# A change to a kernel

A Trainium2 kernel in Tile for eight cores. Each change is traced through the code before it is run; then its result is given, and at the end why.

## The inputs

From the reference program:

~~~python
D_MODEL = 1024
BATCH = 1
SEQ = 256
DEPTH = 2
MIX_W = D_MODEL
GROUP_W = MIX_W // 2
N_EVEN = (DEPTH + 1) // 2
N_ODD = DEPTH // 2
RMS_EPS = 1e-6
D_FF = 2816
HG_HEADS = 4
HG_DK = GROUP_W // HG_HEADS
HG_DV = GROUP_W // HG_HEADS
HG_CHUNK = 32
SC_CH = GROUP_W
CONV_W = 3
ML_HEADS = 4
ML_DH = GROUP_W // ML_HEADS
ML_CHUNK = 64
MB_HEADS = 4
MB_DH = GROUP_W // MB_HEADS
MB_BLOCK = 256
MB_TOPK = 3
MB_QCHUNK = 64
ROPE_THETA = 500000.0
ROPE_DIM = MB_DH // 4
AB_IN = 4 * GROUP_W + 3 * SC_CH
CD_IN = 4 * GROUP_W + 2 * ML_HEADS + 3 * GROUP_W
kernel_name = "hybrid_hgrn2_shortconv_mlstm_moba_macaron"
_drawn_inputs = setup_float32
def setup_float32(seed: int = 0) -> dict:
    key = jax.random.key(0)
    ks = jax.random.split(key, 17)
    def dense(k, shape, fan_in):
        return jax.random.normal(k, shape, jnp.float32) * fan_in ** -0.5
    def gain(k, shape):
        return 1.0 + 0.02 * jax.random.normal(k, shape, jnp.float32)
    gate_bias = jnp.stack([0.1 * jax.random.normal(ks[13], (N_ODD, ML_HEADS), jnp.float32),
                           jnp.linspace(3.0, 6.0, ML_HEADS, dtype=jnp.float32)[None, :]
                           + 0.1 * jax.random.normal(ks[14], (N_ODD, ML_HEADS), jnp.float32)], axis=1)
    return {
        "x": jax.random.normal(ks[0], (BATCH, SEQ, D_MODEL), jnp.float32),
        "ffn_norm": gain(ks[1], (DEPTH, 2, D_MODEL)),
        "ffn_w_in": dense(ks[2], (DEPTH, 2, D_MODEL, 2 * D_FF), D_MODEL),
        "ffn_w_out": dense(ks[3], (DEPTH, 2, D_FF, D_MODEL), D_FF),
        "mix_norm": gain(ks[4], (DEPTH, D_MODEL)),
        "ab_w_in": dense(ks[5], (N_EVEN, D_MODEL, AB_IN), D_MODEL),
        "ab_w_out": dense(ks[6], (N_EVEN, MIX_W, D_MODEL), MIX_W),
        "hgrn_lb_logits": 0.1 * jax.random.normal(ks[7], (DEPTH + 1, HG_HEADS * HG_DK), jnp.float32),
        "hgrn_out_norm": gain(ks[8], (N_EVEN, HG_HEADS, HG_DV)),
        "conv_w": dense(ks[9], (N_EVEN, CONV_W, SC_CH), CONV_W),
        "conv_b": 0.02 * jax.random.normal(ks[10], (N_EVEN, SC_CH), jnp.float32),
        "cd_w_in": dense(ks[11], (N_ODD, D_MODEL, CD_IN), D_MODEL),
        "cd_w_out": dense(ks[12], (N_ODD, MIX_W, D_MODEL), MIX_W),
        "mlstm_gate_bias": gate_bias,
        "mlstm_out_norm": gain(ks[15], (N_ODD, ML_HEADS, ML_DH)),
        "final_norm": gain(ks[16], (D_MODEL,)),
    }
def setup_float32(seed=0):
    import zlib
    import numpy as np
    out = dict(_drawn_inputs(seed))
    spreads = {}
    factors = {'ffn_norm': 3.174,
     'hgrn_lb_logits': 8.0,
     'hgrn_out_norm': 7.911,
     'conv_b': 4.3,
     'mlstm_out_norm': 8.0,
     'final_norm': 2.861}
    for name, (base, spread) in spreads.items():
        noise = np.random.default_rng([zlib.crc32(name.encode()), seed]).standard_normal(out[name].shape)
        drawn = base * np.exp(spread * noise) if base else spread * noise
        out[name] = jnp.asarray(drawn.astype(out[name].dtype))
    for name, factor in factors.items():
        out[name] = (out[name] * factor).astype(out[name].dtype)
    return out
def setup_inputs():
    return {k: jnp.asarray(v).astype(jnp.bfloat16) for k, v in setup_float32(0).items()}
~~~

## The kernel

This version passes the check below. Parts that the changes do not touch are left out, as marked.

~~~python
import math
import numpy as np
import concourse.bass as bass
from concourse import mybir
BF = mybir.dt.bfloat16
F32 = mybir.dt.float32
I32 = mybir.dt.int32
U8 = mybir.dt.uint8
ALU = mybir.AluOpType
ACT = mybir.ActivationFunctionType
AX = mybir.AxisListType
D = 1024
FF = 2816
FS = FF // 8
EPS = 1e-6
# ... lines 16 to 19 left out
def _np_bf16(a):
    import ml_dtypes
    return np.ascontiguousarray(a).astype(ml_dtypes.bfloat16)
def _bc(ap, n, axis):
    u = ap.unsqueeze(axis)
    shape = list(u.shape)
    shape[axis] = n
    return u.to_broadcast(shape) if hasattr(u, "to_broadcast") else u.broadcast_to(shape)
class K:
    pass
def kernel(tc, ins, outs):
# ... lines 31 to 50 stand in the diff
        tc.sbuf_pool(name="work", bufs=2) as sp,
        tc.psum_pool(name="ps", bufs=8) as psp,
    ):
        def psum(dtype=F32, cols=512):
            return psp.tile([128, cols], dtype, name="ps", tag="ps")
        jj, ii = np.meshgrid(np.arange(128), np.arange(128), indexing="ij")
        ident_np = np.eye(128, dtype=np.float32)
        sel_np = (np.arange(128)[:, None] % 16 == np.arange(16)[None, :]).astype(np.float32)
        perm = np.zeros((128, 128), np.float32)
# ... lines 60 to 67 stand in the diff
        sin = np.sin(ang).T.astype(np.float32)
        cs_np = np.concatenate([np.concatenate([cos, cos], 0), np.concatenate([sin, sin], 0)], axis=1)
        maskbig = np.where(jj <= ii, 0.0, 1e9).astype(np.float32)
        cf_np = np.concatenate([ident_np, maskbig], axis=1)
        causal_np = (jj <= ii).astype(np.uint8)
        cb_d = nc.inline_tensor(_np_bf16(cb_np), name="cbf")
# ... lines 74 to 94 stand in the diff
            wo = wp.tile([128, 3, D], BF, name=f"wo{l}{s}")
            src = ffn_w_in[l, s, :, :].rearrange("(c p) n -> p c n", p=128)
            ops = []
            for c0 in range(0, 8, step):
                for g in range(2):
                    ops.append((0.273 * step, lambda c0=c0, g=g: nc.sync.dma_start(
                        out=win[:, c0:c0 + step, g, :], in_=src[:, c0:c0 + step, bass.ds(pid * FS + g * FF, FS)])))
            for m in range(3):
                M = 128 if m < 2 else 96
                ops.append((0.75, lambda m=m, M=M: nc.sync.dma_start(out=wo[0:M, m, :], in_=ffn_w_out[l, s, m * 128:m * 128 + M, :])))
            return (win, wo), ops
        def col_loads(dst, w, spec):
            src = w[0, :, :].rearrange("(c p) n -> p c n", p=128)
            return [(n / 128 * 1.456, lambda d0=d0, s0=s0, n=n: nc.sync.dma_start(out=dst[:, :, d0:d0 + n], in_=src[:, :, bass.ds(s0, n)]))
                    for d0, s0, n in spec]
        def out_loads(dst, w):
            return [(0.38, lambda i=i: nc.sync.dma_start(out=dst[i * 64:(i + 1) * 64, :], in_=w[0, bass.ds(pid * 64 + i * 512, 64), :]))
                    for i in range(2)]
        W = {}
        queue = []
# ... lines 115 to 140 stand in the diff
        queue += o
        W[(1, 0)], o = ffn_loads(1, 0)
        queue += o
        wcd = wp.tile([128, 8, 768], BF, name="wcd")
        wg8 = wp.tile([128, 8, 8], BF, name="wg8")
        queue.append((0.5, lambda: nc.sync.dma_start(out=wg8[:], in_=ins["cd_w_in"][0, :, 2048:2056].rearrange("(c p) n -> p c n", p=128))))
        queue.append((0.1, lambda: nc.sync.dma_start(
            out=gb[:, 64:128], in_=ins["mlstm_out_norm"][0, bass.ds(hd, 1), bass.ds(par * 64, 64)].to_broadcast([128, 64]))))
        for g in range(2):
# ... lines 150 to 155 stand in the diff
            (640, pid * 64 + 3080, 64), (704, pid * 64 + 1536, 64),
            (0, hd * 128, 128), (128, hd * 128 + 512, 128)])
        wcdo = wp.tile([128, D], BF, name="wcdo")
# ... lines 159 to 164 stand in the diff
            if not queue:
                return
            credit[0] += us
            if credit[0] < queue[0][0] * 0.5:
                return
            gate = nc.gpsimd.memset(gate_t[0:1, 0:1], 0.0)
            while queue and credit[0] >= queue[0][0] * 0.5:
                d, f = queue.pop(0)
                credit[0] -= d
                tc.add_manual_dep(f().ins, gate.ins.name, mybir.DependencyInfo(mybir.DependencyClass.Sync, mybir.DependencyReason.DATA),
                                  reason="pace the weight loads")
        zer = pp.tile([128, 128], F32, name="zer")
        nc.vector.memset(zer[:], 0.0)
        epsc = pp.tile([128, 1], F32, name="epsc")
        nc.vector.memset(epsc[:], EPS)
        mhalf = pp.tile([128, 1], F32, name="mhalf")
        nc.vector.memset(mhalf[:], -0.5)
        attn_sb = [pp.tile([128, 128], BF, name=f"attn{h}") for h in range(2)]
        ktil = [pp.tile([128, 5, 128], BF, name=f"ktil{h}") for h in range(2)]
        vml = [pp.tile([128, 129], BF, name=f"vml{h}") for h in range(2)]
        zbuf = pp.tile([128, 258], F32, name="zbuf")
# ... lines 186 to 189 left out
        nc.gpsimd.memset(zbuf[:, 0:2], 0.0)
        NB = 6
        ND = 2
        rsb = [[pp.tile([128, D], BF, name=f"rs{b}{h}") for h in range(2)] for b in range(ND)]
        hTb = [[pp.tile([128, 8, 8, 16], BF, name=f"hT{b}{h}") for h in range(2)] for b in range(ND)]
        Rb = [[pp.tile([128, 8, 16], F32, name=f"R{b}{h}") for h in range(2)] for b in range(ND)]
        shared = [t[:] for grp in (rsb, hTb, Rb) for row in grp for t in row]
        rsb, hTb, Rb = rsb * 3, hTb * 3, Rb * 3
        with tc.collective(replica_groups=GROUPS, shared_outs=shared, sems=36) as cc:
            sem_it = iter(cc.sems)
            def bcast(dst, src, **kw):
                s = next(sem_it)
# ... lines 202 to 243 stand in the diff
                    nc.tensor.transpose(pt[:, c * 32:(c + 1) * 32], xown[:, c * 128:(c + 1) * 128], ident[0:32, 0:32])
                for h in range(2):
                    xr = pp.tile([128, 8, 16], F32, name=f"x0{h}")
                    nc.vector.tensor_copy(xr[:], pt[:, 0:256].rearrange("p (c t) -> p c t", c=8)[:, :, h * 16:(h + 1) * 16])
                    xres[h] = xr
            def send_partial(b, h, po):
                part = sp.tile([128, D], BF, name="part")
                nc.scalar.copy(part[:, 0:512], po[0][:])
                nc.vector.tensor_copy(part[:, 512:1024], po[1][:])
                bcast(rsb[b][h][:], part[:], rearrange="R (S t) c -> S (R t) c")
            def ffn_block(b, h, w, scale, gain):
# ... lines 255 to 258 left out
                def mm(m, ps, cs_, gs=(0, 1), o=0):
                    M = sizes[m]
                    for g in gs:
                        for c in cs_:
                            nc.tensor.matmul(ps[0:M, o + g * 128:o + (g + 1) * 128], win[:, c, g, m * 128:m * 128 + M], hT[h][c],
                                             start=(c == 0), stop=(c == 7))
                def act(m, ps, pu=None):
                    M = sizes[m]
                    sgs[m] = sp.tile([128, 128], BF, name="sg")
                    if R[h] is None:
                        nc.scalar.activation(sgs[m][0:M, :], ps[0:M, 0:128], ACT.Silu)
                        gus[m] = (pu or ps)[0:M, 128:256]
                    else:
                        gu = sp.tile([128, 2, 128], F32, name="gu")
                        nc.vector.tensor_tensor(gu[0:M], ps[0:M, 0:256].rearrange("p (g t) -> p g t", g=2), _bc(R[h][0:M, :], 2, 1), ALU.mult)
                        nc.scalar.activation(sgs[m][0:M, :], gu[0:M, 0, :], ACT.Silu)
                        gus[m] = gu[0:M, 1, :]
                def hmul(m):
                    M = sizes[m]
                    nc.vector.tensor_tensor(hid[0:M, m, :], sgs[m][0:M, :], gus[m], ALU.mult)
                if b == 0 and h == 0:
                    pss = [(psum(), psum()) for _ in range(3)]
                    for c0 in range(0, 8, 2):
# ... lines 282 to 287 stand in the diff
                            hmul(m - 1)
                    yield "i"
                else:
                    for m in range(3):
                        ps = psum()
                        mm(m, ps, range(8))
                        act(m, ps)
                        if m:
                            hmul(m - 1)
                        yield f"i{m}"
                hmul(2)
                po = [psum(), psum()]
# ... lines 300 to 304 left out
                yield "o"
                yield from norm_block(b, h, scale, gain)
            def norm_block(b, h, scale, gain):
                ps = psum()
                for c in range(8):
                    nc.tensor.matmul(ps[:, c * 16:(c + 1) * 16], rsb[b][h][:, c * 128:(c + 1) * 128], sel, start=True, stop=True)
                xn = pp.tile([128, 8, 16], F32, name=f"x{b + 1}{h}")
                nc.vector.scalar_tensor_tensor(xn[:].rearrange("p c t -> p (c t)"), ps[:, 0:128], scale,
                                               xres[h][:].rearrange("p c t -> p (c t)"), ALU.mult, ALU.add)
                xg = sp.tile([128, 8, 16], BF, name="xg")
                nc.vector.tensor_tensor(xg[:], xn[:], _bc(gain, 16, 2), ALU.mult)
                bcast(hTb[b][h][:], xg[:], repeat="R p c t -> S p R c t")
                sq = sp.tile([128, 8, 16], BF, name="sq")
                nc.scalar.activation(sq[:], xn[:], ACT.Square)
                xres[h] = xn
# ... lines 320 to 346 stand in the diff
                rc = sp.tile([128, 1], F32, name="rcol")
                nc.vector.tensor_tensor_reduce(out=junk[:], in0=R[h], in1=identf, scale=1.0, scalar=0.0,
                                               op0=ALU.mult, op1=ALU.add, accum_out=rc[:])
                return rc
# ... lines 351 to 359 stand in the diff
            def mix_out(b, h, y, yT, rows, wo):
                pt = psum(BF, 1024)
                nc.tensor.transpose(pt[:, 0:128], y[:], ident)
                nc.vector.tensor_copy(yT[0:rows, :], pt[0:rows, 0:128])
                po = [psum(), psum()]
                for n in range(2):
                    nc.tensor.matmul(po[n][:], yT[:], wo[:, n * 512:(n + 1) * 512], start=True, stop=True)
                send_partial(b, h, po)
            S_sb = pp.tile([128, 128], BF, name="S_sb")
            def mixer_ab(b, h, scale, gain):
# ... lines 370 to 391 stand in the diff
                    nc.vector.tensor_tensor_scan(P[:, s], f[:, s], zer[:, s], 1.0, ALU.mult, ALU.add)
                Ri = sp.tile([128, 128], F32, name="Ri")
                nc.vector.reciprocal(Ri[:], P[:])
                qd = sp.tile([128, 128], BF, name="qd")
                nc.vector.tensor_tensor(qd[:], q[:], P[:], ALU.mult)
                kt = ktil[h]
                flat = kt[:].rearrange("p a b -> p (a b)")
                diag = flat[:, 0:640].rearrange("p (i r) -> p i r", r=160)[:, :, 0:32]
                nc.vector.tensor_tensor(diag, k[:].rearrange("p (i r) -> p i r", r=32), Ri[:].rearrange("p (i r) -> p i r", r=32), ALU.mult)
                v = sp.tile([128, 128], BF, name="vhg")
                nc.scalar.activation(v[:], pig[:, 0:128], ACT.Copy, scale=rc[:])
                gs = sp.tile([128, 64], F32, name="gs")
                nc.scalar.activation(gs[:], pig[:, 128:192], ACT.Silu, scale=rc[:])
                yield "c1"
                pa = psum()
                nc.tensor.matmul(pa[:, 0:32], kt[:, 0, :], qd[:, 0:32], start=True, stop=True)
                for I in range(1, 5 if h == 0 else 4):
                    nc.vector.tensor_scalar(kt[:, I, 0:I * 32], kt[:, I - 1, 0:I * 32], P[:, I * 32 - 1:I * 32], None, ALU.mult)
                    if I < 4:
                        nc.tensor.matmul(pa[:, I * 32:(I + 1) * 32], kt[:, I, :], qd[:, I * 32:(I + 1) * 32], start=True, stop=True)
                po = psum()
                if h == 1:
                    Pf = sp.tile([128, 128], F32, name="Pf")
                    nc.vector.tensor_tensor_scan(Pf[:], f[:], zer[:], 1.0, ALU.mult, ALU.add)
                    qS = sp.tile([128, 128], BF, name="qS")
                    nc.vector.tensor_tensor(qS[:], q[:], Pf[:], ALU.mult)
                    nc.tensor.matmul(po[:, 0:128], qS[:], S_sb[:], start=True, stop=False)
                nc.vector.copy_predicated(attn_sb[h][:], cau[:], pa[:, 0:128])
                nc.tensor.matmul(po[:, 0:128], attn_sb[h][:], v[:], start=(h == 0), stop=True)
                yield "c2"
                ucb = sp.tile([128, 2, 128], F32, name="ucb")
                nc.vector.tensor_tensor(ucb[:], pcv[:, 0:256].rearrange("p (g t) -> p g t", g=2), _bc(R[h], 2, 1), ALU.mult)
                z = zbuf[64:128, 2 + h * 128:2 + h * 128 + 128]
# ... lines 425 to 435 stand in the diff
                nc.vector.tensor_tensor(gsg[:], gs[:], gbf[:, 0:64], ALU.mult)
                yield "cv"
                jk = sp.tile([128, 128], F32, name="jk")
                ss = sp.tile([128, 4], F32, name="ssm")
                nc.scalar.activation(jk[:], po[:, 0:128], ACT.Square, scale=1.0 / math.sqrt(128.0), accum_out=ss[:, 0:1])
                nc.gpsimd.tensor_scalar(ss[:, 1:2], ss[:, 0:1], EPS, None, ALU.add)
                nc.gpsimd.tensor_tensor(ss[:, 2:3], ss[:, 1:2], mhalf[:], ALU.pow)
                y = sp.tile([128, 128], BF, name="y")
                nc.gpsimd.memset(y[:, 64:128], 0.0)
                nc.vector.scalar_tensor_tensor(y[:, 0:64], po[:, 0:64], ss[:, 2:3], gsg[:], ALU.mult, ALU.mult)
                yield "n"
                mix_out(b, h, y, yT, 64, wabo)
                yield "o"
                if h == 0:
                    ptk = psum(BF, 1024)
                    nc.tensor.transpose(ptk[:, 0:128], kt[:, 4, :], ident)
                    kE = sp.tile([128, 128], BF, name="kE")
                    nc.scalar.copy(kE[:], ptk[:, 0:128])
                    pS = psum()
                    nc.tensor.matmul(pS[:, 0:128], kE[:], v[:], start=True, stop=True)
                    nc.scalar.copy(S_sb[:], pS[:, 0:128])
                    yield "st"
                yield from norm_block(b, h, scale, gain)
            kqm = [pp.tile([128, 2, 128], BF, name=f"kqm{h}") for h in range(2)]
            kqb = [pp.tile([128, 2, 128], BF, name=f"kqb{h}") for h in range(2)]
            vmb = [pp.tile([128, 64], BF, name=f"vmb{h}") for h in range(2)]
            gat = [pp.tile([128, 7, 128], F32, name=f"gat{h}") for h in range(2)]
            acol = [pp.tile([128, 4], F32, name=f"acol{h}") for h in range(2)]
            wgr = pp.tile([128, 8, 2, 128], BF, name="wgr")
            SC = 128.0 ** -0.5
            def prep_cd():
                nc.vector.tensor_copy(gbf[:, 64:130], gb[:, 64:130])
                ghd = nc.gpsimd.partition_id() // 2
                for g in range(2):
                    nc.gpsimd.tensor_copy(wgr[:, :, g, :], wg8[:, :, bass.ds(ghd + g * 4, 1)].to_broadcast([128, 8, 128]))
            def mixer_cd(b, h, scale, gain):
                pg, pm, pb, pv = psum(), psum(), psum(), psum()
                for g in (1, 0):
                    for c in range(8):
# ... lines 475 to 480 stand in the diff
                ax = sp.tile([128, 128], F32, name="ax")
                nc.scalar.activation(ax[:], G[:, 1, :], ACT.Abs, bias=bf_)
                ex = sp.tile([128, 128], F32, name="ex")
                nc.scalar.activation(ex[:], ax[:], ACT.Exp, scale=-1.0)
                lx = sp.tile([128, 128], F32, name="lx")
# ... lines 486 to 501 stand in the diff
                nc.vector.tensor_tensor(t2[:], pr[0:32, 0:256].rearrange("p (g t) -> p g t", g=2), _bc(sinT[:, h * 128:(h + 1) * 128], 2, 1), ALU.mult)
                nc.vector.tensor_tensor(kb[0:32], t1[:], t2[:], ALU.add)
                yield "p3"
                nc.vector.tensor_tensor(G[:, 2, :], mn[:], lx[:], ALU.subtract)
                prevB = 0.0 if h == 0 else gat[0][:, 3, 127:128]
                prevM = 0.0 if h == 0 else gat[0][:, 5, 127:128]
                nc.vector.tensor_tensor_scan(G[:, 3, :], G[:, 2, :], zer[:], prevB, ALU.add, ALU.add)
                nc.vector.scalar_tensor_tensor(G[:, 4, :], G[:, 0, :], bi, G[:, 3, :], ALU.add, ALU.subtract)
                nc.vector.tensor_tensor_scan(G[:, 5, :], G[:, 4, :], G[:, 4, :], prevM, ALU.max, ALU.max)
                nc.vector.tensor_tensor(G[:, 6, :], G[:, 3, :], G[:, 5, :], ALU.add)
                jk = sp.tile([128, 128], F32, name="junkd")
                nc.vector.tensor_tensor_reduce(out=jk[:], in0=G[:, 4, :], in1=identf, scale=1.0, scalar=0.0,
                                               op0=ALU.mult, op1=ALU.add, accum_out=acol[h][:, 0:1])
                jk2 = sp.tile([128, 128], F32, name="junkd")
                nc.vector.tensor_tensor_reduce(out=jk2[:], in0=G[:, 6, :], in1=identf, scale=1.0, scalar=0.0,
                                               op0=ALU.mult, op1=ALU.add, accum_out=acol[h][:, 1:2])
                em = sp.tile([128, 1], F32, name="em")
                nc.scalar.activation(em[:], acol[h][:, 1:2], ACT.Exp, scale=-1.0)
                yield "g"
                psS = psum()
# ... lines 522 to 525 left out
                nc.tensor.matmul(psS[:, o0:o0 + 128], ident, mneg, start=False, stop=True)
                nk = (h + 1) * 128
                mx = sp.tile([128, 4], F32, name="mx")
                nc.vector.reduce_max(mx[:, 0:1], psS[:, 0:nk], axis=AX.X, negate=True)
                nc.vector.tensor_scalar(mx[:, 1:2], mx[:, 0:1], SC, None, ALU.mult)
                Pm = sp.tile([128, 256], BF, name="Pm")
                nc.scalar.activation(Pm[:, 0:nk], psS[:, 0:nk], ACT.Exp, scale=SC, bias=mx[:, 1:2], accum_out=mx[:, 2:3])
                km = kqm[h]
                nc.vector.scalar_tensor_tensor(km[:, 0, :], pm[:, 0:128], SC, R[h], ALU.mult, ALU.mult)
                nc.vector.tensor_tensor(km[:, 1, :], pm[:, 128:256], R[h], ALU.mult)
                nc.scalar.activation(vml[h][:, 0:128], pv[:, 0:128], ACT.Copy, scale=rc[:])
                nc.scalar.activation(vmb[h][:], pv[:, 128:192], ACT.Copy, scale=rc[:])
                oc = sp.tile([128, 64], F32, name="oc")
                nc.vector.tensor_scalar(oc[:], pv[:, 192:256], rc[:], -80.0, ALU.mult, ALU.max)
                so = sp.tile([128, 3, 64], F32, name="so")
                nc.scalar.activation(so[:, 0, :], oc[:], ACT.Exp, scale=-1.0)
                nc.scalar.activation(so[:, 1, :], so[:, 0, :], ACT.Ln, bias=1.0)
                nc.scalar.activation(so[:, 2, :], so[:, 1, :], ACT.Exp, scale=-1.0)
                sgo = sp.tile([128, 64], F32, name="sgo")
                nc.gpsimd.tensor_tensor(sgo[:], so[:, 2, :], gbf[:, 64:128], ALU.mult)
                yield "m1"
                psm = psum()
                for j in range(h + 1):
                    nc.tensor.matmul(psm[:, j * 128:(j + 1) * 128], kqm[j][:, 1, :], km[:, 0, :], start=True, stop=True)
                ptp = psum(BF, 1024)
                for j in range(h + 1):
                    nc.tensor.transpose(ptp[:, j * 128:(j + 1) * 128], Pm[:, j * 128:(j + 1) * 128], ident)
                dds = []
                for j in range(h + 1):
# ... lines 555 to 559 left out
                    dds.append(dd)
                Es = []
                for j in range(h + 1):
                    E = sp.tile([128, 128], F32, name="E")
                    nc.scalar.activation(E[:], dds[j][:], ACT.Exp, scale=-1.0)
                    Es.append(E)
# ... lines 566 to 568 left out
                pn = psum()
# ... lines 570 to 573 left out
                pob = psum()
# ... lines 575 to 578 left out
                yield "m2"
                dn = sp.tile([128, 8], F32, name="dn")
                jk3 = sp.tile([128, 128], F32, name="jk")
                nc.scalar.activation(jk3[:], pn[:, 0:128], ACT.Square, scale=1.0 / math.sqrt(128.0), accum_out=dn[:, 4:5])
# ... lines 583 to 586 left out
                nc.vector.scalar_tensor_tensor(dn[:, 5:6], dn[:, 3:4], EPS, dn[:, 4:5], ALU.mult, ALU.add)
                nc.gpsimd.tensor_tensor(dn[:, 6:7], dn[:, 5:6], mhalf[:], ALU.pow)
                nc.vector.scalar_tensor_tensor(y[:, 0:64], pn[:, 0:64], dn[:, 6:7], sgo[:], ALU.mult, ALU.mult)
                yield "x"
                yT = sp.tile([128, 128], BF, name="yT")
                mix_out(b, h, y, yT, 128, wcdo)
                yield "o"
                yield from norm_block(b, h, scale, gain)
            def final(h):
                rc = rcol(h)
                pt = psum(BF, 1024)
                hc = sp.tile([128, 8, 8, 16], BF, name="hc")
                nc.vector.tensor_copy(hc[:], hTb[5][h][:].rearrange("p r c t -> p c r t"))
                for c in range(8):
                    nc.tensor.transpose(pt[:, c * 128:(c + 1) * 128], hc[:, c, :, :].rearrange("p r t -> p (r t)"), ident)
                ot = sp.tile([128, D], BF, name="ot", tag="big")
                nc.scalar.activation(ot[:, 0:512], pt[:, 0:512], ACT.Copy, scale=rc[:])
# ... lines 604 to 620 stand in the diff
                yield from final(h)
# ... lines 622 to 628 stand in the diff
                    assert got == what, (tok, got)
            for c in chains.values():
                assert next(c, None) is None
            assert not queue
~~~

## The check

Each version is built for the chip and then run in the instruction-level simulator with its race detector on. The run must end, and the outputs must be finite and agree with the reference within bounds. A version can fail by a data race, a semaphore race, a deadlock, NaN or inf, wrong values, a read of memory that it has not written, or a refusal by the build. The simulator fills memory that was never written with NaN and refuses most reads of bytes that still belong to an earlier tile. Tile gives a tile its slot at its first write; tiles of one tag take their slots in the order in which the code first writes them, while other ready work may be reordered; a deadlock over slots is found when the kernel is built. The race detector takes semaphore waits and drains, with what follows from them, as order. Queue order serves between TensorE's matmuls and transposes, except in the row-tile case below; on another engine it does not order a compute instruction's write after an earlier compute instruction's read, whatever the distance. It also counts as data races, when nothing orders them, two engines on one PSUM bank and 32-partition quadrant, reads included; two matmuls from different row tiles of one tiling mode into one bank and quadrant; and two Pool instructions in which different Q7 cores both read or both write the same 16 partitions, the cores being counted from each operand's start partition. A wait on an engine's compute instruction covers its earlier compute instructions. Most reads of SBUF or PSUM bytes last written under another tensor's name are refused, padding included.

## Change 1, to the kernel above

~~~diff
--- before.py
+++ after.py
@@ -31,20 +31,17 @@
     with tc.manual_schedule():
         _kernel(tc, ins, outs)
 SCRIPT = """
-A.n0 A.i L.3 B.n0 B.i0 A.o L.1.5 B.i1 B.i2 A.s L.1.5 B.o L.1.5 A.r L.0.7
-A.p1 A.p2 B.s L.1.5 B.r L.0.7 A.c1 B.p1 B.p2 A.c2 A.cv A.n A.o L.2.2 A.st B.c1 B.c2 A.s L.1.5 A.r L.0.7 B.cv B.n B.o L.2.2
-A.i0 A.i1 B.s L.1.5 A.i2 B.r L.0.7 A.o L.2.2 B.i0 B.i1 A.s L.1.5 B.i2 A.r L.0.7 B.o L.2.2
-A.i0 A.i1 B.s L.1.5 A.i2 B.r L.0.7 A.o L.2.2 B.i0 B.i1 A.s L.1.5 B.i2 A.r L.0.7 B.o L.2.2
-A.p1 A.p2 A.p3 B.s L.1.5 B.r L.0.7 A.g A.m1 B.p1 B.p2 B.p3 A.m2 A.x A.o L.2.2 B.g B.m1 A.s L.1.5 A.r L.0.7 B.m2 B.x B.o L.2.2
-A.i0 A.i1 B.s A.i2 B.r A.o L.20 B.i0 B.i1 A.s B.i2 A.r B.o
+X.warm A.n0 A.ia B.n0 A.i L.1.5 B.i0 A.o L.1.5 X.own X.late B.i1 B.i2 A.s L.1.5 B.o L.1.5 A.r L.1.5
+A.pa A.pb B.s L.1.5 A.pd A.c1 B.r L.0.7 B.pa A.c2 B.pb A.cv A.n B.pd B.c1 A.o L.1.5 A.st B.c2 B.cv A.s L.1.5 B.n A.r L.1.5 A.i0 B.o L.1.5
+A.i1 B.s L.1.5 A.i2 B.r L.0.7 A.o L.1.5 B.i0 B.i1 A.s L.1.5 B.i2 A.r L.0.7 B.o L.1.5
+A.i0 A.i1 B.s L.1.5 A.i2 B.r L.0.7 A.o L.1.5 B.i0 X.cd B.i1 A.s L.1.5 B.i2 A.r L.0.7 B.o L.1.5 X.lnexp
+A.pa A.pb B.s L.1.5 A.pd B.r L.0.7 A.p3 A.g A.m1 B.pa A.m2 B.pb A.x B.pd A.o L.1.5 B.p3 B.g B.m1 A.s L.1.5 B.m2 A.r L.1.5 B.x X.silu A.i0 B.o L.1.5
+A.i1 B.s A.i2 B.r A.o L.20 B.i0 B.i1 A.s B.i2 A.r B.o
 A.f B.s B.r B.f
 """
 def _kernel(tc, ins, outs):
     nc = tc.nc
     out = outs[0]
-    pid = nc.partition_id()
-    hd = pid // 2
-    par = pid % 2
     with (
         tc.sbuf_pool(name="wts", bufs=1) as wp,
         tc.sbuf_pool(name="per", bufs=1) as pp,
@@ -60,8 +57,11 @@
         for p in range(16):
             perm[p + 16, p] = -1.0
             perm[p, p + 16] = 1.0
+        eps_np = np.zeros((128, 16), np.float32)
+        eps_np[0] = _np_bf16(np.float32(EPS * D)).astype(np.float32)
+        eps_np[1] = np.float32(EPS * D) - eps_np[0]
         maskneg = np.where(ii <= jj, 0.0, -1e30).astype(np.float32)
-        cb_np = np.concatenate([ident_np, sel_np, perm, maskneg, np.full((128, 128), 1.0 / D, np.float32)], axis=1)
+        cb_np = np.concatenate([ident_np, sel_np, perm, maskneg, np.full((128, 128), 1.0 / D, np.float32), eps_np], axis=1)
         inv = np.float32(500000.0) ** (-np.arange(16, dtype=np.float32) * np.float32(2.0) / np.float32(32))
         ang = np.arange(256, dtype=np.float32)[:, None] * inv[None, :]
         cos = np.cos(ang).T.astype(np.float32)
@@ -74,21 +74,32 @@
         cs_d = nc.inline_tensor(cs_np, name="csn")
         cf_d = nc.inline_tensor(cf_np, name="cff")
         cu_d = nc.inline_tensor(causal_np, name="cau")
-        cb = pp.tile([128, 528], BF, name="cb")
+        cb = pp.tile([128, 544], BF, name="cb")
         ident, sel = cb[:, 0:128], cb[:, 128:144]
         permT, mneg, ones_d = cb[:, 144:272], cb[:, 272:400], cb[:, 400:528]
+        epsr = cb[:, 528:544]
         cs = pp.tile([32, 512], F32, name="cs")
         cosT, sinT = cs[:, 0:256], cs[:, 256:512]
         cf = pp.tile([128, 256], F32, name="cf")
         identf, mbig = cf[:, 0:128], cf[:, 128:256]
         cau = pp.tile([128, 128], U8, name="cau")
         x = ins["x"]
-        stg = pp.tile([128, 128], BF, name="stg")
-        nc.vector.memset(stg[:], 0.0)
         xin = [pp.tile([128, D], BF, name=f"xin{h}") for h in range(2)]
         nc.sync.dma_start(out=xin[0][:], in_=x[0, 0:128, :])
         nc.scalar.dma_start(out=cb[:], in_=cb_d[:, :])
-        nc.sync.dma_start(out=stg[0:32, :], in_=ins["ffn_norm"][:, :, :].rearrange("l s (c p) -> (l s c) p", p=128))
+        stg = pp.tile([56, 128], BF, name="stg")
+        stl = pp.tile([7, 128], BF, name="stl")
+        nc.scalar.dma_start(out=stg[0:32, :], in_=ins["ffn_norm"][:, :, :].rearrange("l s (c p) -> (l s c) p", p=128))
+        nc.scalar.dma_start(out=stg[32:48, :], in_=ins["mix_norm"][:, :].rearrange("l (c p) -> (l c) p", p=128))
+        nc.scalar.dma_start(out=stg[48:56, :], in_=ins["final_norm"][:].rearrange("(c p) -> c p", p=128))
+        nc.vector.memset(stl[:], 0.0)
+        apid = nc.scalar.partition_id()
+        nc.scalar.dma_start(out=stl[0:3, :], in_=ins["hgrn_lb_logits"][:, bass.ds((apid // 2) * 128, 128)])
+        nc.scalar.dma_start(out=stl[3:6, 64:128], in_=ins["conv_w"][0, :, bass.ds(apid * 64, 64)])
+        nc.scalar.dma_start(out=stl[6:7, 64:128], in_=ins["conv_b"][:, bass.ds(apid * 64, 64)])
+        pid = nc.sync.partition_id()
+        hd = pid // 2
+        par = pid % 2
         ffn_w_in, ffn_w_out = ins["ffn_w_in"], ins["ffn_w_out"]
         def ffn_loads(l, s, step=4):
             win = wp.tile([128, 8, 2, FS], BF, name=f"win{l}{s}")
@@ -115,26 +126,21 @@
         W[(0, 0)], ops0 = ffn_loads(0, 0, 2)
         for _, f in ops0[:4]:
             f()
-        nc.scalar.dma_start(out=xin[1][:], in_=x[0, 128:256, :])
+        nc.sync.dma_start(out=xin[1][:], in_=x[0, 128:256, :])
         for _, f in ops0[4:]:
             f()
-        nc.sync.dma_start(out=stg[32:48, :], in_=ins["mix_norm"][:, :].rearrange("l (c p) -> (l c) p", p=128))
-        nc.sync.dma_start(out=stg[48:56, :], in_=ins["final_norm"][:].rearrange("(c p) -> c p", p=128))
-        nc.sync.dma_start(out=stg[56:59, :], in_=ins["hgrn_lb_logits"][:, bass.ds(hd * 128, 128)])
-        nc.sync.dma_start(out=stg[59:62, 64:128], in_=ins["conv_w"][0, :, bass.ds(pid * 64, 64)])
-        nc.sync.dma_start(out=stg[62:63, 64:128], in_=ins["conv_b"][:, bass.ds(pid * 64, 64)])
         xown = pp.tile([32, D], BF, name="xown")
         for h in range(2):
             nc.sync.dma_start(out=xown[h * 16:(h + 1) * 16, :], in_=x[0, bass.ds(pid * 16 + h * 128, 16), :])
         gb = pp.tile([128, 130], BF, name="gb")
         nc.sync.dma_start(out=gb[:, 0:64], in_=ins["hgrn_out_norm"][0, bass.ds(hd, 1), bass.ds(par * 64, 64)].to_broadcast([128, 64]))
-        nc.scalar.dma_start(out=cau[:], in_=cu_d[:, :])
-        nc.scalar.dma_start(out=cf[:], in_=cf_d[:, :])
         wab = wp.tile([128, 8, 640], BF, name="wab")
         queue += col_loads(wab, ins["ab_w_in"], [
             (128, hd * 128 + 512, 128), (0, hd * 128, 128),
             (448, pid * 64 + 1024, 64), (512, hd * 128 + (1 - par) * 64 + 1024, 64), (576, pid * 64 + 1536, 64),
             (256, pid * 64 + 3072, 64), (320, pid * 64 + 2560, 64), (384, pid * 64 + 2048, 64)])
+        queue.insert(2, (0.36, lambda: nc.sync.dma_start(out=cf[:, 0:128], in_=cf_d[:, 0:128])))
+        queue.insert(3, (0.1, lambda: nc.sync.dma_start(out=cau[:], in_=cu_d[:, :])))
         wabo = wp.tile([128, D], BF, name="wabo")
         queue += out_loads(wabo, ins["ab_w_out"])
         W[(0, 1)], o = ffn_loads(0, 1)
@@ -150,6 +156,7 @@
             queue.append((0.06, lambda g=g: nc.sync.dma_start(
                 out=gb[:, 128 + g:129 + g], in_=ins["mlstm_gate_bias"][0, g:g + 1, bass.ds(hd, 1)].to_broadcast([128, 1]))))
         queue.append((0.2, lambda: nc.sync.dma_start(out=cs[:], in_=cs_d[:, :])))
+        queue.append((0.36, lambda: nc.sync.dma_start(out=cf[:, 128:256], in_=cf_d[:, 128:256])))
         queue += col_loads(wcd, ins["cd_w_in"], [
             (256, hd * 128 + 2056, 128), (384, hd * 128 + 2568, 128),
             (512, pid * 64 + 1024, 64), (576, hd * 128 + (1 - par) * 64 + 1024, 64),
@@ -159,6 +166,8 @@
         queue += out_loads(wcdo, ins["cd_w_out"])
         W[(1, 1)], o = ffn_loads(1, 1)
         queue += o
+        warm_t = pp.tile([128, 128], BF, name="warm_t")
+        nc.vector.memset(warm_t[:], 0.0)
         gate_t = pp.tile([1, 8], F32, name="gate_t")
         credit = [0.0]
         def release(us):
@@ -202,42 +211,49 @@
                 inc = cc.remote_dma_broadcast_einops(dst, src, remote_sem=s, **kw)
                 cc.wait_inc(s, inc, acquire=[dst])
             gcol = pp.tile([128, 64], F32, name="gcol")
-            def gain_columns(cols=slice(0, 32)):
+            gcl = pp.tile([128, 8], F32, name="gcl")
+            def gain_columns():
                 pt = psum(BF, 1024)
-                nc.tensor.transpose(pt[:, 0:128], stg[:], ident)
-                nc.vector.tensor_copy(gcol[:, cols], pt[:, cols])
+                nc.tensor.transpose(pt[:, 0:56], stg[:], ident[0:56, 0:56])
+                nc.vector.tensor_copy(gcol[:, 0:56], pt[:, 0:56])
+                pt = psum(BF, 1024)
+                nc.tensor.transpose(pt[:, 0:7], stl[:], ident[0:7, 0:7])
+                nc.vector.tensor_copy(gcl[:, 0:7], pt[:, 0:7])
+                nc.vector.reduce_max(lbx[:, 0:1], gcl[:, 0:3], axis=AX.X, negate=True)
             def gains(idx):
                 return gcol[:, idx * 8:(idx + 1) * 8]
             gbf = pp.tile([128, 130], F32, name="gbf")
             lbx = pp.tile([128, 16], F32, name="lbx")
             def late_consts():
-                gain_columns(slice(32, 64))
-                L = gcol[:, 56:59]
-                nc.vector.reduce_max(lbx[:, 0:1], L, axis=AX.X, negate=True)
-                nc.scalar.activation(lbx[:, 1:4], L, ACT.Exp, bias=lbx[:, 0:1], accum_out=lbx[:, 4:5])
                 nc.vector.reciprocal(lbx[:, 5:6], lbx[:, 4:5])
                 nc.vector.tensor_tensor(lbx[:, 6:7], lbx[:, 1:2], lbx[:, 5:6], ALU.mult)
                 nc.vector.tensor_scalar(lbx[:, 7:8], lbx[:, 6:7], -0.5, 0.5, ALU.mult, ALU.add)
                 nc.vector.tensor_scalar(lbx[:, 8:9], lbx[:, 6:7], 0.5, 0.5, ALU.mult, ALU.add)
                 nc.vector.tensor_scalar(lbx[:, 9:10], lbx[:, 7:8], -1.0, None, ALU.mult)
-                nc.vector.tensor_copy(lbx[:, 10:11], lbx[:, 7:8])
                 nc.vector.tensor_copy(gbf[:, 0:64], gb[:, 0:64])
             hT, R, xres = [None, None], [None, None], [None, None]
+            sq0 = [pp.tile([128, 4], F32, name=f"ss0{h}") for h in range(2)]
+            junk0 = [sp.tile([128, D], BF, name=f"junk0{h}", tag="big") for h in range(2)]
+            def initial_stats():
+                nc.scalar.activation(junk0[0][:], xin[0][:], ACT.Square, scale=1.0 / 32.0, accum_out=sq0[0][:, 0:1])
+                nc.scalar.activation(junk0[1][:], xin[1][:], ACT.Square, scale=1.0 / 32.0, accum_out=sq0[1][:, 0:1])
+                gain_columns()
+                nc.scalar.activation(lbx[:, 1:4], gcl[:, 0:3], ACT.Exp, bias=lbx[:, 0:1], accum_out=lbx[:, 4:5])
+                nc.scalar.preload_act_table_set("silu_and_others")
             def initial(h):
-                ss = sp.tile([128, 4], F32, name="ss0")
-                junk = sp.tile([128, D], BF, name="junk0", tag="big")
-                nc.scalar.activation(junk[:], xin[h][:], ACT.Square, scale=1.0 / 32.0, accum_out=ss[:, 0:1])
+                ss, junk = sq0[h], junk0[h]
                 nc.gpsimd.tensor_scalar(ss[:, 1:2], ss[:, 0:1], EPS, None, ALU.add)
                 nc.gpsimd.tensor_tensor(ss[:, 2:3], ss[:, 1:2], mhalf[:], ALU.pow)
                 nc.vector.tensor_scalar(junk[:], xin[h][:], ss[:, 2:3], None, ALU.mult)
                 pt = psum(BF, 1024)
                 for c in range(8):
                     nc.tensor.transpose(pt[:, c * 128:(c + 1) * 128], junk[:, c * 128:(c + 1) * 128], ident)
-                if h == 0:
-                    gain_columns()
-                h0 = pp.tile([128, 8, 128], BF, name=f"h0{h}")
-                nc.vector.tensor_tensor(h0[:], pt[:].rearrange("p (c t) -> p c t", c=8), _bc(gains(0), 128, 2), ALU.mult)
-                hT[h] = [h0[:, c, :] for c in range(8)]
+                hT[h] = []
+                for c0 in range(0, 8, 2):
+                    h0 = pp.tile([128, 2, 128], BF, name=f"h0{h}{c0}")
+                    nc.vector.tensor_tensor(h0[:], pt[:, c0 * 128:c0 * 128 + 256].rearrange("p (c t) -> p c t", c=2),
+                                            _bc(gains(0)[:, c0:c0 + 2], 128, 2), ALU.mult)
+                    hT[h] += [h0[:, 0, :], h0[:, 1, :]]
             def own_rows():
                 pt = psum(BF, 1024)
                 for c in range(8):
@@ -282,6 +298,8 @@
                         for m in range(3):
                             for g in range(2):
                                 mm(m, pss[m][g], range(c0, c0 + 2), (g,))
+                        if c0 == 2:
+                            yield "ia"
                     for m in range(3):
                         act(m, *pss[m])
                         if m:
@@ -320,27 +338,36 @@
                 hT[h] = [hTb[b][h][:, :, c, :] for c in range(8)]
                 yield "s"
                 pv = psum()
+                nc.tensor.matmul(pv[:, 0:16], ones_d, epsr, start=True, stop=False)
                 for c in range(8):
-                    nc.tensor.matmul(pv[:, 0:16], ones_d, sq[:, c, :], start=(c == 0), stop=(c == 7))
-                v = sp.tile([128, 16], F32, name="v")
-                nc.vector.tensor_scalar(v[:], pv[:, 0:16], EPS, None, ALU.add)
-                r = rsqrt_newton(v, 16)
+                    nc.tensor.matmul(pv[:, 0:16], ones_d, sq[:, c, :], start=False, stop=(c == 7))
+                r = rsqrt(pv[:, 0:16], (b, h) in ((0, 1), (3, 1)))
                 bcast(Rb[b][h][:], r[:], repeat="R p t -> S p R t")
                 R[h] = Rb[b][h][:].rearrange("p r t -> p (r t)")
                 yield "r"
-            def rsqrt_newton(v, n):
-                r = sp.tile([128, n], F32, name="nr0")
-                nc.vector.tensor_scalar(r[:].bitcast(I32), v[:].bitcast(I32), -0.5, float(0x5F3759DF), ALU.mult, ALU.add)
-                for it in range(2):
-                    a = sp.tile([128, n], F32, name="nra")
-                    nc.gpsimd.tensor_tensor(a[:], r[:], r[:], ALU.mult)
-                    bb = sp.tile([128, n], F32, name="nrb")
-                    nc.gpsimd.tensor_tensor(bb[:], a[:], v[:], ALU.mult)
-                    cc_ = sp.tile([128, n], F32, name="nrc")
-                    nc.gpsimd.tensor_scalar(cc_[:], bb[:], -0.5, 1.5, ALU.mult, ALU.add)
-                    r2 = sp.tile([128, n], F32, name=f"nr{it + 1}")
-                    nc.gpsimd.tensor_tensor(r2[:], cc_[:], r[:], ALU.mult)
-                    r = r2
+            def rsqrt(v, on_pool):
+                n = 16
+                r0 = sp.tile([128, n], F32, name="nr0")
+                nc.vector.tensor_scalar(r0[:].bitcast(I32), v.bitcast(I32), -0.5, float(0x5F3759DF), ALU.mult, ALU.add)
+                K0, K1, K2 = 0.6127941085140428, -2.0433116606707884, 1.876612925211116
+                a = sp.tile([128, n], F32, name="nra")
+                u = sp.tile([128, n], F32, name="nru")
+                w = sp.tile([128, n], F32, name="nrw")
+                r = sp.tile([128, n], F32, name="nr1")
+                if on_pool:
+                    vs = sp.tile([128, n], F32, name="nrv")
+                    nc.vector.tensor_scalar(vs[:], v, K0, None, ALU.mult)
+                    nc.gpsimd.tensor_tensor(a[:], r0[:], r0[:], ALU.mult)
+                    nc.gpsimd.tensor_tensor(u[:], a[:], vs[:], ALU.mult)
+                    nc.gpsimd.tensor_scalar(w[:], u[:], K1, None, ALU.add)
+                    nc.gpsimd.tensor_tensor(a[:], w[:], u[:], ALU.mult)
+                    nc.gpsimd.tensor_scalar(w[:], a[:], K2, None, ALU.add)
+                    nc.gpsimd.tensor_tensor(r[:], w[:], r0[:], ALU.mult)
+                else:
+                    nc.vector.scalar_tensor_tensor(a[:], r0[:], K0, r0[:], ALU.mult, ALU.mult)
+                    nc.vector.tensor_tensor(u[:], a[:], v, ALU.mult)
+                    nc.vector.scalar_tensor_tensor(w[:], u[:], K1, u[:], ALU.add, ALU.mult)
+                    nc.vector.scalar_tensor_tensor(r[:], w[:], K2, r0[:], ALU.add, ALU.mult)
                 return r
             def rcol(h):
                 junk = sp.tile([128, 128], F32, name="junkd")
@@ -351,9 +378,11 @@
             def feat(h, w, col, ps, slot):
                 for c in range(8):
                     nc.tensor.matmul(ps[:, slot * 128:(slot + 1) * 128], w[:, c, col:col + 128], hT[h][c], start=(c == 0), stop=(c == 7))
-            def toks(b, h, w, col, n, ps):
+            def token_major(b, h):
                 hc = sp.tile([128, 8, 8, 16], BF, name="hc")
                 nc.vector.tensor_copy(hc[:], hTb[b - 1][h][:].rearrange("p r c t -> p c r t"))
+                return hc
+            def toks(hc, w, col, n, ps):
                 for c in range(8):
                     nc.tensor.matmul(ps[:, 0:n], hc[:, c, :, :].rearrange("p r t -> p (r t)"), w[:, c, col:col + n],
                                      start=(c == 0), stop=(c == 7))
@@ -370,22 +399,24 @@
                 pqf, pcv, pig = psum(), psum(), psum()
                 feat(h, wab, 128, pqf, 1)
                 feat(h, wab, 0, pqf, 0)
-                rc = rcol(h)
+                yield "pa"
+                hc = token_major(b, h)
+                toks(hc, wab, 448, 192, pig)
+                feat(h, wab, 256, pcv, 0)
+                feat(h, wab, 320, pcv, 1)
+                yield "pb"
                 qf = sp.tile([128, 2, 128], F32, name="qf")
                 nc.vector.tensor_tensor(qf[:], pqf[:, 0:256].rearrange("p (g t) -> p g t", g=2), _bc(R[h], 2, 1), ALU.mult)
                 th = sp.tile([128, 128], F32, name="th")
                 nc.scalar.activation(th[:], qf[:, 1, :], ACT.Tanh, scale=0.5)
                 q = sp.tile([128, 128], F32, name="q")
                 nc.scalar.activation(q[:], qf[:, 0, :], ACT.Silu)
-                yield "p1"
-                toks(b, h, wab, 448, 192, pig)
-                feat(h, wab, 256, pcv, 0)
-                feat(h, wab, 320, pcv, 1)
-                yield "p2"
+                rc = rcol(h)
+                yield "pd"
                 f = sp.tile([128, 128], F32, name="f")
                 k = sp.tile([128, 128], F32, name="k")
                 nc.vector.tensor_scalar(f[:], th[:], lbx[:, 7:8], lbx[:, 8:9], ALU.mult, ALU.add)
-                nc.scalar.activation(k[:], th[:], ACT.Identity, scale=lbx[:, 9:10], bias=lbx[:, 10:11])
+                nc.scalar.activation(k[:], th[:], ACT.Identity, scale=lbx[:, 9:10], bias=lbx[:, 7:8])
                 P = sp.tile([128, 128], F32, name="P")
                 for ch in range(4):
                     s = slice(ch * 32, ch * 32 + 32)
@@ -425,11 +456,11 @@
                 nc.vector.tensor_tensor(z, ucb[0:64, 0, :], ucb[0:64, 1, :], ALU.mult)
                 y0 = sp.tile([128, 128], F32, name="y0")
                 c = slice(64, 128)
-                nc.scalar.activation(y0[c, :], z, ACT.Identity, scale=gcol[c, 61:62], bias=gcol[c, 62:63])
+                nc.scalar.activation(y0[c, :], z, ACT.Identity, scale=gcl[c, 5:6], bias=gcl[c, 6:7])
                 y1 = sp.tile([128, 128], F32, name="y1")
-                nc.vector.scalar_tensor_tensor(y1[c, :], zbuf[c, 1 + h * 128:129 + h * 128], gcol[c, 60:61], y0[c, :], ALU.mult, ALU.add)
+                nc.vector.scalar_tensor_tensor(y1[c, :], zbuf[c, 1 + h * 128:129 + h * 128], gcl[c, 4:5], y0[c, :], ALU.mult, ALU.add)
                 y2 = sp.tile([128, 128], F32, name="y2")
-                nc.vector.scalar_tensor_tensor(y2[c, :], zbuf[c, h * 128:128 + h * 128], gcol[c, 59:60], y1[c, :], ALU.mult, ALU.add)
+                nc.vector.scalar_tensor_tensor(y2[c, :], zbuf[c, h * 128:128 + h * 128], gcl[c, 3:4], y1[c, :], ALU.mult, ALU.add)
                 yT = sp.tile([128, 128], BF, name="yT")
                 nc.vector.tensor_tensor(yT[c, :], y2[c, :], ucb[c, 1, :], ALU.mult)
                 gsg = sp.tile([128, 64], F32, name="gsg")
@@ -475,6 +506,12 @@
                         nc.tensor.matmul(pg[:, g * 128:(g + 1) * 128], wgr[:, c, g, :], hT[h][c], start=(c == 0), stop=(c == 7))
                 feat(h, wcd, 256, pb, 0)
                 feat(h, wcd, 384, pb, 1)
+                yield "pa"
+                hc = token_major(b, h)
+                toks(hc, wcd, 512, 256, pv)
+                feat(h, wcd, 0, pm, 0)
+                feat(h, wcd, 128, pm, 1)
+                yield "pb"
                 G = gat[h]
                 nc.vector.tensor_tensor(G[:, 0:2, :], pg[:, 0:256].rearrange("p (g t) -> p g t", g=2), _bc(R[h], 2, 1), ALU.mult)
                 bi, bf_ = gbf[:, 128:129], gbf[:, 129:130]
@@ -486,16 +523,12 @@
                 nc.scalar.activation(lx[:], ex[:], ACT.Ln, bias=1.0)
                 mn = sp.tile([128, 128], F32, name="mn")
                 nc.vector.tensor_scalar(mn[:], G[:, 1, :], bf_, 0.0, ALU.add, ALU.min)
-                yield "p1"
                 kb = kqb[h]
                 nc.vector.tensor_tensor(kb[:], pb[:, 0:256].rearrange("p (g t) -> p g t", g=2), _bc(R[h], 2, 1), ALU.mult)
-                toks(b, h, wcd, 512, 256, pv)
                 rc = rcol(h)
-                yield "p2"
+                yield "pd"
                 pr = psum()
                 nc.tensor.matmul(pr[:, 0:256], permT, kb[:].rearrange("p g t -> p (g t)"), start=True, stop=True)
-                feat(h, wcd, 0, pm, 0)
-                feat(h, wcd, 128, pm, 1)
                 t1 = sp.tile([32, 2, 128], F32, name="t1")
                 t2 = sp.tile([32, 2, 128], F32, name="t2")
                 nc.vector.tensor_tensor(t1[:], kb[0:32], _bc(cosT[:, h * 128:(h + 1) * 128], 2, 1), ALU.mult)
@@ -604,17 +637,18 @@
                 nc.vector.tensor_scalar(ot[:, 512:1024], pt[:, 512:1024], rc[:], None, ALU.mult)
                 nc.sync.dma_start(out=out[0, h * 128:(h + 1) * 128, :], in_=ot[:])
                 yield "f"
+            def warm(n=56):
+                wt = psum()
+                for _ in range(n):
+                    nc.tensor.matmul(wt[:, 0:128], warm_t[:], warm_t[:], start=True, stop=True)
             def chain(h):
+                if h == 0:
+                    initial_stats()
                 initial(h)
-                if h == 1:
-                    own_rows()
-                    late_consts()
                 yield "n0"
                 yield from ffn_block(0, h, W[(0, 0)], 0.5, gains(4))
                 yield from mixer_ab(1, h, 1.0, gains(1))
                 yield from ffn_block(2, h, W[(0, 1)], 0.5, gains(2))
-                if h == 0:
-                    prep_cd()
                 yield from ffn_block(3, h, W[(1, 0)], 0.5, gains(5))
                 yield from mixer_cd(4, h, 1.0, gains(3))
                 yield from ffn_block(5, h, W[(1, 1)], 0.5, gains(6))
@@ -622,7 +656,10 @@
             chains = {"A": chain(0), "B": chain(1)}
             for tok in SCRIPT.split():
                 who, what = tok.split(".", 1)
-                if who == "L":
+                if who == "X":
+                    {"own": own_rows, "late": late_consts, "cd": prep_cd, "lnexp": lambda: nc.scalar.preload_act_table_set("natural_log_exp_and_others"),
+                     "silu": lambda: nc.scalar.preload_act_table_set("silu_and_others"), "warm": warm}[what]()
+                elif who == "L":
                     release(float(what))
                 else:
                     got = next(chains[who])
~~~

### Trace

1. The diff, in order.
- SCRIPT: new order, new tokens (`X.*`, `ia`, `pa`, `pb`, `pd`), new `L` credits. `pid` moves to the sync engine.
- Constants: `eps_np` adds 16 columns to `cb` (544), named `epsr`.
- `stg` becomes [56,128]. New `stl` [7,128] holds logits, conv weights and bias. Loads move to the scalar queue.
- `xin[1]` goes to sync. `cf` and `cau` become queue items of 0.36, 0.1 and 0.36.
- `warm_t` and `warm()` add dummy matmuls into tag `ps`.
- `gcl`, `gain_columns`, `late_consts`, `initial_stats`: statistics earlier, `junk0` pair on tag `big`, `h0` in four pieces.
- `ffn_block` yields `ia`. `norm_block` adds eps by matmul. `rsqrt` replaces `rsqrt_newton`.
- `token_major` is split from `toks`. The mixers are reordered. The conv reads `gcl`.
- `chain` loses its three setup calls, which become `X` tokens.

2. Do the tokens match the yields? Mixer ab yields pa pb pd c1 c2 cv n o, st for A only, s, r. Row 2 gives A.pa A.pb A.pd A.c1 A.c2 A.cv A.n A.o A.st A.s A.r and the same for B up to B.o, with B.s in row 3. Mixer cd yields pa pb pd p3 g m1 m2 x o s r, and row 5 has them. `A.i0` sits at the end of rows 2 and 5, so rows 3 and 6 start at `A.i1`. The assertion on `got` holds.

3. Is the eps term right? `ones_d` is 1/1024 everywhere, and `epsr` carries EPS*D in two bf16 pieces in rows 0 and 1. The product is about 1e-6 in every column, the chain opens with `start=True`, and the eight matmuls follow with `start=False`. One group, one bank: it closes.

4. Does `rsqrt` converge? At r0 exact, u = 0.6128; (0.6128 - 2.0433)*0.6128 + 1.8766 = 1.000. In the Pool branch every Pool operand (`r0`, `vs`, `a`, `u`, `w`, `r`) is SBUF. In the Vector branch `tensor_tensor(u[:], a[:], v, ...)` has one PSUM input, within the PSUM page's limit in the Trainium skill of one PSUM tensor input per VectorE instruction.

5. Who writes `gcl` and `lbx`? `stl` is zeroed, then rows 0-2, 3-5 and 6 are loaded. The transpose into `pt[:, 0:7]` has an odd count. The Trainium skill's PSUM page says that an odd count of 2-byte elements zeroes the half-word after the last one. That is column 7, which `gcl[:, 0:7]` does not take. Columns 3, 4, 5, 6 replace old 59 to 62 in order. `lbx[:, 0:5]` is written in `initial_stats`, before `X.late`. `lbx[:, 7:8]` as the bias equals the removed copy.

6. Are PSUM slots enough? Row 1 peaks at six `pss` tiles plus B's `pt`: 7 of 8. In row 2 the largest set is A.pcv, A.po and B's pqf, pig, pcv, with `pa` passing through. In row 5, B's pg, pb, pv and pm stand beside A's pn: 5. For `work` tags, at most two instances of each mixer tile live together (one A and one B, or two of B as for `dd` and `E`), which fits two buffers. No cycle shows.

7. Is `xres` set before its use? `X.own` precedes A.s, whose segment reads it. `S_sb` is written at A.st before B.c2, and `zbuf` at A.cv before B.cv. These close.

8. Are the weights issued before their readers? The DMAs in `queue` do not exist until `release` pops them. An item pops when the total credit T reaches the cost before it plus half its own: `while queue and credit[0] >= queue[0][0] * 0.5`. Cumulative costs:
- wab 640/128*1.456 = 7.28, plus 0.36 + 0.1: 7.74
- wabo 0.76: 8.5
- each FFN 4*1.092 + 3*0.75 = 6.618: 15.118 and 21.736
- wg8 0.5, gb 0.1, gate bias 0.12, cs 0.2, second cf 0.36: 23.016
- wcd 768/128*1.456 = 8.736: 31.752

Row 1 credit is 5*1.5 = 7.5. The last wab item needs 7.012 + 0.364 = 7.376, so A.pb finds all of wab.

9. The middle trips. Row 2 adds 8.2, to 15.7. At A.i0 T is 14.2, and the last `win01` piece needs 11.776 + 0.546 = 12.322. Row 3 adds 7.4, to 23.1, and W(1,0) needs 21.361 for its last piece. At `X.cd` T is 23.1 + 1.5 + 0.7 + 1.5 = 26.8; `gb` and `wg8` are out by 22.456. These close.

10. The last trip, row 5. Row 4 adds 1.5 + 0.7 + 1.5 + 1.5 + 0.7 + 1.5 = 7.4, to 30.5. Then `A.pa A.pb` come with no `L` between. The wcd spec ends with `(0, hd * 128, 128), (128, hd * 128 + 512, 128)`. The item for columns 0:128 starts at 28.84 and needs 29.568: out. The item for columns 128:256 starts at 30.296 and needs 31.024. At 30.5 the credit left is 0.204 against 0.728, so it stays queued. The next release is `B.s L.1.5`, after A.pb.

11. What does A.pb read? The moved lines `feat(h, wcd, 0, pm, 0)` and `feat(h, wcd, 128, pm, 1)` now stand before `yield "pb"`. The second takes `w[:, c, 128:256]` as stationary for c = 0..7. Does another DMA write these columns? The spec pieces cover 256:384, 384:512, the four 64s from 512 to 768, 0:128 and 128:256, so only the queued item does. `wcd` sits in a `bufs=1` pool under its own name, and nothing else printed fills it. Since the load is created later in program order, Tile sees a read and then a write, and makes the DMA wait for the matmuls. Those matmuls read bytes never written, on every schedule.

12. Would the old order have shown this? Old credits by the end of row 4 were 8.2 + 3*8.8 = 34.6, above the old total through wcd of 31.292, and these reads came after p2. The reduced credits and the earlier reads together open the gap.

13. Weighing. Steps 2 to 7 and 9 close. Step 10 is certain, independent of timing: the matmul over `wcd[:, c, 128:256]` in A.pb precedes its only load. The forecast is a refused read of memory never written; were it let through, the fill would carry NaN into `pm` and `km`. The read comes first.

Verdict before the run: it reads memory that it has not written, or goes out of bounds (chance of passing: 5 in 100).

### Result

The version read memory that it had not written, or went out of bounds.

~~~text
concourse.bass_interp.WorkerFailure: Worker process crashed during simulation: 1 (exit code 1), 2 (exit code 1), 3 (exit code 1), 4 (exit code 1), 5 (exit code 1), 6 (exit code 1), 7 (exit code 1), 8 (exit code 1)
Worker 1 raised RuntimeError: Attempt to read data for sbuf tensor wcd_154 (id: 24) accessed memory that's uninitialized
(The other workers' errors are in this exception's `raised`, and on stderr.)
~~~

## Trying a fix

Step 10 found it: `wcd_154` is unwritten in columns 128:256 at A.pb, credit being 30.5 against 31.024. The same slip recurs at row 6's A.o: the last `wo11` piece needs 38.755, credit is 38.7. At least 0.524 more, given before row 5, cures both.

~~~diff
--- before.py
+++ after.py
@@ -35,5 +35,5 @@
 A.pa A.pb B.s L.1.5 A.pd A.c1 B.r L.0.7 B.pa A.c2 B.pb A.cv A.n B.pd B.c1 A.o L.1.5 A.st B.c2 B.cv A.s L.1.5 B.n A.r L.1.5 A.i0 B.o L.1.5
 A.i1 B.s L.1.5 A.i2 B.r L.0.7 A.o L.1.5 B.i0 B.i1 A.s L.1.5 B.i2 A.r L.0.7 B.o L.1.5
-A.i0 A.i1 B.s L.1.5 A.i2 B.r L.0.7 A.o L.1.5 B.i0 X.cd B.i1 A.s L.1.5 B.i2 A.r L.0.7 B.o L.1.5 X.lnexp
+A.i0 A.i1 B.s L.1.5 A.i2 B.r L.0.7 A.o L.1.5 B.i0 X.cd B.i1 A.s L.1.5 B.i2 A.r L.0.7 B.o L.2.2 X.lnexp
 A.pa A.pb B.s L.1.5 A.pd B.r L.0.7 A.p3 A.g A.m1 B.pa A.m2 B.pb A.x B.pd A.o L.1.5 B.p3 B.g B.m1 A.s L.1.5 B.m2 A.r L.1.5 B.x X.silu A.i0 B.o L.1.5
 A.i1 B.s A.i2 B.r A.o L.20 B.i0 B.i1 A.s B.i2 A.r B.o
~~~

The last release of row 4 now brings the total to 31.2, above 31.024, so the load of `wcd` columns 128:256 is created before A.pb. The surplus carries on: 39.4 before A.o of row 6, above 38.755. `wcdo` and `win11` were already in time, and the queue still empties at L.20. No tile or semaphore is added. The remaining risk is a fault elsewhere in the large change that the early stop hid. Chance of passing: 85 in 100.

The patched version passed the check.

The run confirms that credit of 31.2 brings the load ahead of its reader; the patched version was not run on a chip. The patch cures the fault and gives up a little of the lowered pacing. The forecast's "the queue still empties at L.20" is false: 39.4 passes 38.755 at row 5's last `L.1.5`. The shortfall at row 6's A.o rests on left-out matmuls and was never run alone.

## Why change 1 failed

`release` emits a load only when the credit left reaches half its cost, and Tile takes its order from the program as emitted: a read emitted before the load makes Tile order the load after it. Larger credits and a shorter queue had kept these loads first. A chip would be harmed too: the matmuls would multiply whatever SBUF held there.

The trace in hindsight. Step 10 decided it, with step 11 placing the read. Step 12 is false in one number, "the old total through wcd of 31.292", and its last sentence leaves out a part of the cause. The old queue lacked all three `cf`/`cau` items (0.36 + 0.1 + 0.36 = 0.82), so its total was 31.752 - 0.82 = 30.932; 34.6 still covers it. Without that 0.82 the last piece of `wcd` would need 30.204, which 30.5 reaches, so it took the longer queue as well as the reduced credits and the earlier reads.

The trace stopped at row 5 and missed the shortfall in row 6, where 38.7 of credit falls 0.055 short of what the last `wo` piece of W(1,1) needs. The matmuls that likely read it are left out, and that failure is not run; the 0.7 added in row 4 removes it in the patched version.

The passing run, whose tiles are the same, supports step 6's conclusion that the slots suffice, which partly rested on left-out lines.

To carry over. When a change lowers the credits that pace queued loads, adds items to their queue, or moves a read to an earlier token, add up credit against queue cost at every first reader, through the last row, and check that the load has been emitted by then.
